# A change to a kernel

A Trainium2 kernel in Tile for eight cores. Each change is traced through the code before it is run; then its result is given, and at the end why.

## The inputs

From the reference program:

~~~python
D_MODEL = 1024
BATCH = 1
SEQ = 1024
DEPTH = 2
GRID_W = 64
CTX_LEN = 256
N_MIXERS = 2
EPS = 1e-6
D_RNN = 1024
RG_BLOCKS = 8
RG_BLOCK = D_RNN // RG_BLOCKS
CONV_W = 4
CONV_LEFT = 2
RG_C = 8.0
DA_HEADS = 8
DA_HEAD_DIM = D_MODEL // DA_HEADS // 2
ROPE_THETA = 10000.0
Q_BLOCK = 128
N_EXPERTS = 32
N_GROUPS = 4
EXPERTS_PER_GROUP = N_EXPERTS // N_GROUPS
TOP_K = 2
D_EXPERT = 512
MOE_BLOCK = 128
kernel_name = 'hybrid_rglru_diffattn_groupmoe_block'
_drawn_inputs = setup_float32
def setup_float32(seed: int = 0) -> dict:
    key = jax.random.key(0)
    ks = iter(jax.random.split(key, 40))
    f32 = jnp.float32
    nrm = lambda shape, sc: jax.random.normal(next(ks), shape, f32) * sc
    n_rg = (DEPTH + N_MIXERS - 1) // N_MIXERS
    n_da = DEPTH // N_MIXERS
    D = D_MODEL
    a8 = jax.random.uniform(next(ks), (n_rg, 2, D_RNN), f32, 0.9, 0.999)
    p = a8 ** (1.0 / RG_C)
    rg_lambda = jnp.log(p) - jnp.log1p(-p)
    return {
        'x': nrm((BATCH, SEQ, D), 1.0),
        'c': nrm((BATCH, D), 1.0),
        'ctx': nrm((BATCH, CTX_LEN, D), 1.0),
        'c_ctx': nrm((D,), 1.0),
        'w_mod': nrm((DEPTH, D, 6 * D), 0.5 * D ** -0.5),
        'b_mod': nrm((DEPTH, 6 * D), 0.02),
        'norm1_g': 1.0 + nrm((DEPTH, D), 0.05),
        'norm2_g': 1.0 + nrm((DEPTH, D), 0.05),
        'rg_w_in': nrm((n_rg, D, 2 * D_RNN), D ** -0.5),
        'rg_conv_w': nrm((n_rg, CONV_W, D_RNN), CONV_W ** -0.5),
        'rg_conv_b': nrm((n_rg, D_RNN), 0.02),
        'rg_gate_a_w': nrm((n_rg, 2, RG_BLOCKS, RG_BLOCK, RG_BLOCK), RG_BLOCK ** -0.5),
        'rg_gate_a_b': nrm((n_rg, 2, D_RNN), 0.02),
        'rg_gate_x_w': nrm((n_rg, 2, RG_BLOCKS, RG_BLOCK, RG_BLOCK), RG_BLOCK ** -0.5),
        'rg_gate_x_b': nrm((n_rg, 2, D_RNN), 0.02),
        'rg_lambda': rg_lambda,
        'rg_w_out': nrm((n_rg, D_RNN, D), D_RNN ** -0.5),
        'da_w_qkv': nrm((n_da, D, 3 * D), D ** -0.5),
        'da_lambda': nrm((n_da, 4, DA_HEAD_DIM), 0.1),
        'da_subln_g': 1.0 + nrm((n_da, 2 * DA_HEAD_DIM), 0.05),
        'da_w_o': nrm((n_da, D, D), D ** -0.5),
        'router_w': nrm((D, N_EXPERTS), D ** -0.5),
        'router_bias': nrm((N_EXPERTS,), 0.01),
        'moe_w_gate': nrm((DEPTH, N_EXPERTS, D, D_EXPERT), D ** -0.5),
        'moe_w_up': nrm((DEPTH, N_EXPERTS, D, D_EXPERT), D ** -0.5),
        'moe_w_down': nrm((DEPTH, N_EXPERTS, D_EXPERT, D), D_EXPERT ** -0.5),
        'final_g': 1.0 + nrm((D,), 0.05),
    }
def setup_float32(seed=0):
    import zlib
    import numpy as np
    out = dict(_drawn_inputs(seed))
    spreads = {}
    factors = {'rg_gate_a_b': 6.961, 'rg_gate_x_b': 4.724, 'da_subln_g': 4.146}
    for name, (base, spread) in spreads.items():
        noise = np.random.default_rng([zlib.crc32(name.encode()), seed]).standard_normal(out[name].shape)
        drawn = base * np.exp(spread * noise) if base else spread * noise
        out[name] = __import__('jax').numpy.asarray(drawn.astype(out[name].dtype))
    for name, factor in factors.items():
        out[name] = (out[name] * factor).astype(out[name].dtype)
    return out
def setup_inputs():
    return {k: jnp.asarray(v).astype(jnp.bfloat16) for k, v in setup_float32(0).items()}
~~~

## The kernel

This version passes the check below. Parts that the changes do not touch are left out, as marked.

~~~python
import math
import numpy as np
import ml_dtypes
import concourse.bass as bass
from concourse import mybir
BF = mybir.dt.bfloat16
F = mybir.dt.float32
HF = mybir.dt.float16
U32 = mybir.dt.uint32
I32 = mybir.dt.int32
A = mybir.ActivationFunctionType
O = mybir.AluOpType
X = mybir.AxisListType.X
RG = [list(range(8))]
R8 = ("core_a", "core_b", "hbm")
EPS = 1e-6
NOV = 9
NS = 3
def input_shard_spec():
    return {
        "w_mod": (None, None, R8),
        "b_mod": (None, R8),
        "rg_conv_w": (None, None, R8),
        "rg_conv_b": (None, R8),
        "rg_gate_a_w": (None, None, R8, None, None),
        "rg_gate_x_w": (None, None, R8, None, None),
        "rg_gate_a_b": (None, None, R8),
        "rg_gate_x_b": (None, None, R8),
        "rg_lambda": (None, None, R8),
    }
def rope_np():
# ... lines 32 to 38 left out
    for d in range(128):
        b, o = d // 32, d % 32
        if o < 16:
            rot[b * 32 + o + 16, d] = -1.0
        else:
            rot[b * 32 + o - 16, d] = 1.0
    return cs, rot
def kernel(tc, ins, outs):
# ... lines 47 to 49 left out
    V, S, G, T = nc.vector, nc.scalar, nc.gpsimd, nc.tensor
# ... lines 51 to 75 left out
    htab = [nc.dram_tensor("htab0", [1280, 1024], BF), nc.dram_tensor("htab1", [1024, 1024], BF)]
    yt_ = [nc.dram_tensor("ytab%d" % h, [1280, 512], BF) for h in range(2)]
    ytab = [[t_[:] for t_ in yt_], [t_[0:1024, :] for t_ in yt_]]
    def exch(outap, inap, kind, pat):
        with tc.collective(replica_groups=RG, shared_outs=[outap], sems=1) as cc:
            inc = cc.remote_dma_broadcast_einops(outap, inap, remote_sem=cc.sems[0], **{kind: pat})
            cc.wait_inc(cc.sems[0], inc, acquire=[outap])
    def pools(stack, **kw):
        g = tc.tile_pool(**kw)
        p = g.__enter__()
        stack.append(g)
        return p
    st = []
    P = pools(st, name="P", bufs=1)
    cbt = P.tile([128, 512], BF, name="cbt")
    nc.sync.dma_start(out=cbt[:], in_=cb[:])
    identb, trib, onesb, rotb = (cbt[:, i * 128:(i + 1) * 128] for i in range(4))
    identf = P.tile([128, 128], F, name="identf")
    ch = P.tile([128, 772], HF, name="ch")
    dmy = P.tile([128, 2], F, name="dmy")
    cm = P.tile([128, 128], F, name="cm")
# ... lines 97 to 100 left out
    vecT = P.tile([128, 96], F, name="vecT")
    mod = [P.tile([128, 48, 2], F, name="mod%d" % l) for l in range(2)]
    xo = P.tile([128, 8, 160], F, name="xo")
    rw = P.tile([128, 8, 32], BF, name="rw")
    rbias = P.tile([128, 32], BF, name="rbias")
    W0s, E_s = [], []
    EE_s = []
    EE = pools(EE_s, name="EE", bufs=1)
    Ep = pools(E_s, name="E", bufs=1, side="right")
    EPs = []
    PS = pools(EPs, name="PSE", bufs=2, space=bass.MemoryType.PSUM)
    EN = mybir.EngineType
    rows = Ep.tile([28, 128], BF, name="rows")
    rows2 = Ep.tile([53, 128], BF, name="rows2")
    onesf = Ep.tile([128, 128], F, name="onesf")
    upad = Ep.tile([128, 1286], BF, name="upad")
# ... lines 117 to 119 left out
    lv = Ep.tile([128, 4, 64], BF, name="lv")
    wmod = [EE.tile([128, 8, 768], BF, name="wmod", bufs=2) for _ in range(2)]
    xT = Ep.tile([128, 8, 1280], BF, name="xT", tag="xT")
    ssq = Ep.tile([128, 10], F, name="ssq")
    win = Ep.tile([128, 8, 256], BF, name="win")
    gw = Ep.tile([128, 4, 128], BF, name="gw")
    wout = Ep.tile([128, 8, 1024], BF, name="wout")
    zr = Ep.tile([128, 512], BF, name="zr")
    G.memset(zr[:], 0.0)
    xt_ = {}
    def load_mod(l):
        nc.sync.dma_start(out=wmod[l][:], in_=ins["w_mod"][l].rearrange("(k p) f -> p k f", p=128))
    def load_win(h):
        nc.sync.dma_start(out=win[:, :, h * 128:h * 128 + 128], in_=ins["rg_w_in"][0].rearrange("(k p) f -> p k f", p=128)[:, :, bass.ds(pid * 128 + 1024 * h, 128)])
    def load_x(t):
        xt_[t] = EE.tile([128, 1024], BF, name="xt", bufs=8)
        nc.sync.dma_start(out=xt_[t][:], in_=ins["x"][0, t * 128:(t + 1) * 128, :] if t < 8 else ins["ctx"][0, (t - 8) * 128:(t - 7) * 128, :])
    def proc_x(t, act):
        tp = PS.tile([128, 8, 128], BF, name="tpx", tag="tp")
        for k in range(8):
            T.transpose(tp[:, k, :], xt_[t][:, k * 128:(k + 1) * 128], identb)
        V.tensor_copy(xT[:, :, t * 128:(t + 1) * 128], tp[:])
        sq = EE.tile([128, 1024], BF, name="sq", bufs=2)
        if act:
            S.activation(sq[:], xt_[t][:], A.Square, accum_out=ssq[:, t:t + 1])
        else:
            V.scalar_tensor_tensor(sq[:], xt_[t][:], 1.0, xt_[t][:], op0=O.mult, op1=O.mult, accum_out=ssq[:, t:t + 1])
    CH = [(0, 512), (512, 512), (1024, 256)]
# ... lines 148 to 182 left out
    vps = PS.tile([128, 28], BF, name="vps", tag="tp")
# ... lines 184 to 189 left out
    sc_f = Ep.tile([128, 16], F, name="sc_f")
    S.activation(sc_f[:], cv, A.Silu)
    hl = Ep.tile([128, 8, 4], BF, name="hl")
# ... lines 193 to 196 left out
    sp4 = Ep.tile([128, 6], F, name="sp4")
    ls, sgl = vecT[:, 82:86], vecT[:, 86:87]
    vps2 = PS.tile([128, 53], BF, name="vps2", tag="tp")
# ... lines 200 to 202 left out
    lp = Ep.tile([128, 2, 64], F, name="lp")
# ... lines 204 to 209 left out
    gabh = Ep.tile([128, 4], F, name="gabh")
    V.tensor_scalar(gabh[:, 0:2], gab, 0.5, None, op0=O.mult)
    V.tensor_scalar(gabh[:, 2:4], gxb, 0.5, None, op0=O.mult)
    dg = Ep.tile([128, 4, 128], BF, name="dg")
# ... lines 214 to 216 left out
    def adaln(l):
        mp = PS.tile([128, 12, 2, 2], F, name="mp", tag="mm", bufs=4)
        for q in range(6):
            for k in range(8):
                T.matmul(mp[:, q].rearrange("p a b -> p (a b)"), wmod[l][:, k, q * 128:(q + 1) * 128], hl[:, k, :], start=(k == 0), stop=(k == 7))
        mown = Ep.tile([128, 6, 2], F, name="mown", bufs=2)
        V.tensor_tensor(mown[:], mp[:, 0:6, 0, :], bmodT[:, l * 6:(l + 1) * 6].unsqueeze(2).broadcast_to([128, 6, 2]), op=O.add)
        V.tensor_tensor(mown[:], mown[:], mp[:, 0:6, 1, :], op=O.add)
        exch(mod[l][:].rearrange("p (r q) c -> p r (q c)", r=8), mown[:].rearrange("p q c -> p (q c)"), "repeat", "R p f -> S p R f")
    def mv(l, m, cond):
        return mod[l][:, m * 8:(m + 1) * 8, cond]
    def gsc(pool, l, m, gv, cond, nm):
        t = pool.tile([128, 8], F, name=nm)
        V.scalar_tensor_tensor(t[:], mv(l, m, cond), 1.0, gv[:, l * 8:(l + 1) * 8], op0=O.add, op1=O.mult)
        return t
# ... lines 232 to 253 left out
    wsc = [Ep.tile([128, 8, 256], BF, name="wsc%d" % c, tag="wsc%d" % c) for c in range(2)]
    shl = Ep.tile([128, 8, 4], BF, name="shl")
# ... lines 256 to 259 left out
    for k in range(8):
        if k % 2 == 0:
            V.tensor_scalar(wsc[0][:, k, 128:256], win[:, k, 128:256], g1[0][:, k:k + 1], None, op0=O.mult)
        else:
            S.activation(wsc[0][:, k, 128:256], win[:, k, 128:256], A.Copy, scale=g1[0][:, k:k + 1])
    for c in (1, 0):
        for k in range(8):
            G.tensor_scalar(wsc[c][:, k, 0:128], win[:, k, 0:128], g1[c][:, k:k + 1], None, op0=O.mult)
    rsc = Ep.tile([128, 10], F, name="rsc")
# ... lines 269 to 272 left out
    rstd = Ep.tile([128, 1280], F, name="rstd", tag="rq")
    dgr = EE.tile([128, 10, 128], F, name="dgr")
    bp = PS.tile([128, 2, 4], F, name="bp", tag="bp", bufs=1)
    bia0 = Ep.tile([128, 2, 2], F, name="bia0")
    bia = Ep.tile([128, 2, 2], F, name="bia")
    def shift_bias(yu):
        for k in range(8):
            T.matmul(bp[:, yu, :], win[:, k, yu * 128:(yu + 1) * 128], shl[:, k, :], start=(k == 0), stop=(k == 7))
        V.tensor_copy(bia0[:, yu], bp[:, yu, 0:2])
        V.tensor_tensor(bia[:, yu], bia0[:, yu], bp[:, yu, 2:4], op=O.add)
    def diag_rstd(ci):
        o, n = CH[ci]
        t0, tn = o // 128, n // 128
        V.tensor_tensor(dgr[:, t0:t0 + tn], identf[:].unsqueeze(1).broadcast_to([128, tn, 128]), rsc[:, t0:t0 + tn].unsqueeze(2).broadcast_to([128, tn, 128]), op=O.mult)
    def row_rstd(ci):
        o, n = CH[ci]
        t0, tn = o // 128, n // 128
        rp = PS.tile([128, 512], F, name="rps", tag="tp")
        T.matmul(rp[:, 0:n], onesf[:], dgr[:, t0:t0 + tn].rearrange("p t c -> p (t c)"), start=True, stop=True)
        S.copy(rstd[:, o:o + n], rp[:, 0:n])
    uoff = [2, 514, 1029]
    ysb = Ep.tile([128, 1280], F, name="ysb")
    def proj(yu, ci):
        o, n = CH[ci]
        c = 1 if ci == 2 else 0
        mp = PS.tile([128, 512], F, name="yups", tag="mm", bufs=4)
        for k in range(8):
            T.matmul(mp[:, 0:n], wsc[c][:, k, yu * 128:(yu + 1) * 128], xT[:, k, o:o + n], start=(k == 0), stop=(k == 7))
        return mp
    def unnorm(yu, ci, mp):
        o, n = CH[ci]
        c = 1 if ci == 2 else 0
        V.tensor_tensor(ysb[:, o:o + n], mp[:, 0:n], rstd[:, o:o + n], op=O.mult)
        if yu:
            S.activation(upad[:, uoff[ci]:uoff[ci] + n], ysb[:, o:o + n], A.Identity, bias=bia[:, 1, c:c + 1])
    uc = Ep.tile([128, 1280], BF, name="uc")
    def conv(ci):
        o, n = CH[ci]
        mp = PS.tile([128, 512], F, name="cps", tag="mm", bufs=4)
        for k in range(4):
            a = uoff[ci] - 2 + k
            T.matmul(mp[:, 0:n], dg[:, k, :], upad[:, a:a + n], start=(k == 0), stop=(k == 3))
        S.activation(uc[:, o:o + n], mp[:, 0:n], A.Identity, bias=convb)
# ... lines 316 to 338 left out
    wg0 = W0.tile([128, 4, 8, 512], BF, name="wg0")
    wu0 = W0.tile([128, 4, 8, 512], BF, name="wu0")
    wd0 = W0.tile([128, 4, 4, 1024], BF, name="wd0")
    def load_w(w, j, l, src):
        return nc.sync.dma_start(out=w[:, j], in_=src[l, bass.ds(pid + 8 * j, 1)].rearrange("o (k p) f -> p (o k) f", p=128))
    wl = []
    def chain(i):
        if len(wl) >= 2:
            tc.add_manual_dep(i.ins, wl[-2].ins.name, mybir.DependencyInfo(mybir.DependencyClass.Sync, mybir.DependencyReason.DATA), reason="at most two large loads in flight")
        wl.append(i)
# ... lines 349 to 355 left out
    trs = [None, Ep.tile([128, 1280], F, name="tr1")]
    tis = [Ep.tile([128, 1280], F, name="ti%d" % d) for d in range(2)]
    ats = [None, Ep.tile([128, 1280], F, name="at1")]
    def gate(gi, d, tt):
        for ci in ((2, 0, 1), (2, 1, 0))[d]:
            o, n = CH[ci]
            mp = PS.tile([128, 512], F, name="gps", tag="mm", bufs=4)
            T.matmul(mp[:, 0:n], gw[:, gi * 2 + d, :], uc[:, o:o + n], start=True, stop=True)
            S.activation(tt[:, o:o + n], mp[:, 0:n], A.Tanh, bias=gabh[:, gi * 2 + d:gi * 2 + d + 1], scale=0.5)
    def decay(d):
        S.activation(ats[d][:], trs[d][:], A.Exp, bias=sp4[:, 4 + d:5 + d], scale=sp4[:, 4 + d:5 + d])
        S.activation(trs[d][:], trs[d][:], A.Tanh, bias=sp4[:, 2 + d:3 + d], scale=sp4[:, 2 + d:3 + d])
    def gated(d):
        V.scalar_tensor_tensor(tis[d][:], tis[d][:], 1.0, uc[:], op0=O.add, op1=O.mult)
# ... lines 370 to 373 left out
    big = Ep.tile([128, 4, 1280], F, name="hbig", tag="xT")
# ... lines 375 to 385 left out
    zT = Ep.tile([128, 8, 160], BF, name="zT", tag="wsc0")
    yg = Ep.tile([128, 1280], BF, name="yg", tag="rq")
# ... lines 388 to 394 left out
    at, b = ats[0], tis[0]
    for o, n in parts:
        G.tensor_tensor(b[:, o:o + n], b[:, o:o + n], trs[0][:, o:o + n], op=O.mult)
    at, b = ats[1], tis[1]
# ... lines 399 to 403 left out
    at, b = ats[0], tis[0]
    prev = 0.0
    for i, (o, n) in enumerate(parts):
        V.tensor_tensor_scan(h0[:, o:o + n], at[:, o:o + n], b[:, o:o + n], prev, O.mult, O.add)
        prev = h0[:, o + n - 1:o + n]
        E_ = V if i == 2 else G
        E_.tensor_tensor(h1[:, o:o + n], h0[:, o:o + n], h1[:, o:o + n], op=O.add)
        dst = zT[:, :, 128:160] if i == 0 else zT[:, 4 * (i - 1):4 * i, 0:128]
        s_ = 8 if i == 0 else 4
        E_.tensor_tensor(dst, h1[:, o:o + n].rearrange("p (s t) -> p s t", s=s_), yg[:, o:o + n].rearrange("p (s t) -> p s t", s=s_), op=O.mult)
    zo = Ep.tile([128, 8, 160], BF, name="zo", tag="wsc1")
    def warm(psp, tag, bufs, w, r, cnt, wp=None):
        if wp is None:
            wp = psp.tile([128, 512], F, name="warm", tag=tag, bufs=bufs)
        n_ = int(np.prod(r.shape[1:]))
        o_ = wp[:, 0:n_] if len(r.shape) == 2 else wp[:, 0:n_].rearrange("p (a b) -> p a b", b=r.shape[-1])
        for _ in range(cnt):
            T.matmul(o_, w, r, start=True, stop=True)
    warm(PS, "mm", 4, onesb, zT[:, 4:7].rearrange("p s t -> p (s t)"), 9)
    front.__exit__(None, None, None)
    exch(zo[:], zT[:], "rearrange", "R p S f -> S p R f")
    SEG = [(0, 128, 0), (128, 32, 1)]
    wqkv = P.tile([128, 8, 3, 128], BF, name="wqkv")
    rope = P.tile([128, 2, 1024], BF, name="rope")
    def mid0(t):
        for w in (wqkv[0:1, 0, 0, 0:1], rope[0:1, 0, 0:1]):
            G.tensor_copy(w, t)
        for i in range(3):
            nc.sync.dma_start(out=wqkv[:, :, i, :], in_=ins["da_w_qkv"][0].rearrange("(k p) f -> p k f", p=128)[:, :, bass.ds(pid * 128 + 1024 * i, 128)])
        nc.sync.dma_start(out=rope[:], in_=ccs[:].rearrange("p (a t) -> p a t", a=2))
    def residual(op_fn, l, m, segs, pool, psp, tag, bufs, pre, nxt=None):
        n = segs[-1][0] + segs[-1][1]
        rp = psp.tile([128, 160], F, name="rp", tag=tag, bufs=bufs)
        S.activation(dmy[:, 0:1], pre, A.Sqrt, bias=epst, scale=0.0)
        for kk in range(8):
# ... lines 439 to 441 left out
            sq = pool.tile([128, 160], BF, name="rsq", bufs=3)
            S.activation(sq[:, 0:n], xo[:, kk, 0:n], A.Square)
            T.matmul(rp[:, 0:n], onesb, sq[:, 0:n], start=(kk == 0), stop=(kk == 7))
        rs = P.tile([128, 160], F, name="rs", bufs=1)
        S.activation(rs[:, 0:n], rp[:, 0:n], A.Sqrt, bias=epst, scale=1.0 / 1024)
        ri = P.tile([128, 160], F, name="ri", bufs=1)
# ... lines 448 to 451 left out
    def mm_out(w, z, n, psp, tag, bufs):
        def fn(kk):
            op = psp.tile([128, 160], F, name="ops", tag=tag, bufs=bufs)
            for k in range(8):
                T.matmul(op[:, 0:n], w[:, k, kk * 128:(kk + 1) * 128], z[:, k, 0:n], start=(k == 0), stop=(k == 7))
            return op
        return fn
    def normmod(pool, rs, l, mshift, gv, segs, h):
        n = segs[-1][0] + segs[-1][1]
        t1 = pool.tile([128, 8, 160], F, name="nm_t1", tag="nm_t1")
        gsh = [(gsc(pool, l, mshift + 1, gv, c, "nm_g%d" % c), mv(l, mshift, c)) for (_, _, c) in segs]
        for hf in range(2):
            ks = slice(hf * 4, hf * 4 + 4)
            V.tensor_tensor(t1[:, ks, 0:n], xo[:, ks, 0:n], rs[:, 0:n].unsqueeze(1).broadcast_to([128, 4, n]), op=O.mult)
            for (o, nn, c) in segs:
                gs, sh = gsh[c]
                for k in range(hf * 4, hf * 4 + 4):
# ... lines 469 to 472 left out
                    elif k % 2 == 0:
                        S.activation(h[:, k, o:o + nn], t1[:, k, o:o + nn], A.Identity, bias=sh[:, k:k + 1], scale=gs[:, k:k + 1])
                    else:
                        G.tensor_scalar(h[:, k, o:o + nn], t1[:, k, o:o + nn], gs[:, k:k + 1], sh[:, k:k + 1], op0=O.mult, op1=O.add)
    def moe(l, rs, wg, wu, wd, side, mid=None):
        ctx = l == 0
        ns = 2 if ctx else 1
        n = 160 if ctx else 128
        segs = SEG[:ns]
        nt = 8 * ns
        w_ = slice(0, ns)
        ms, m2s, m3s = [], [], []
        M = pools(ms, name="M%d" % l, bufs=1, side=side)
        PM = pools(ms, name="PM%d" % l, bufs=1, space=bass.MemoryType.PSUM)
        gps = [PM.tile([128, 512], F, name="gp%d" % i) for i in range(2)]
        ups = [PM.tile([128, 512], F, name="up%d" % i) for i in range(2)]
        M2 = pools(m2s, name="MA%d" % l, bufs=1, side=side)
        h2 = M2.tile([128, 8, 160], F, name="h2f")
        h2b = M2.tile([128, 8, 128 * ns], BF, name="h2b")
        h2l = M2.tile([128, 8, 128 * ns], BF, name="h2l")
# ... lines 493 to 500 left out
        rowsb = M2.tile([128, 2, 1024], BF, name="rowsb")
        for si, (o, nn, c) in reversed(list(enumerate(segs))):
            tp = PM.tile([128, 8, 128], BF, name="tpr", tag="ty", bufs=3)
            for k in range(8):
                T.transpose(tp[0:nn, k, :], h2b[:, k, o:o + nn], identb)
            (V.tensor_copy if si else S.copy)(rowsb[0:nn, si, :].rearrange("p (k d) -> p k d", k=8), tp[0:nn])
        infa = M.tile([128, 8, 96], BF, name="infa")
        nw = ns + 1
        tab = htab[l][:].rearrange("(r t) f -> r t f", r=8)
        lg = PM.tile([128, 2, 32], F, name="lg", tag="mm")
        sg = M.tile([128, 2, 32], F, name="sg")
        ss = M.tile([128, 2, 32], F, name="ss")
        g8 = M.tile([128, 2, 4, 8], F, name="g8")
        gs4 = M.tile([128, 2, 4], F, name="gs4")
        gm = M.tile([128, 2], F, name="gm")
        m8 = M.tile([128, 2, 8], F, name="m8")
        e8 = M.tile([128, 2, 8], U32, name="e8")
        e8f = M.tile([128, 2, 2], F, name="e8f")
        oh = M.tile([128, 2, 2, 32], F, name="oh")
        msk = M.tile([128, 2, 32], BF, name="msk")
        info = M.tile([128, 3, 32], BF, name="info")
        with tc.collective(replica_groups=RG, shared_outs=[htab[l][:], infa[:]], sems=ns + 1) as cc:
            incs = [None, None]
            def send(si):
                o, nn, c = segs[si]
                incs[si] = cc.remote_dma_broadcast_einops(tab[:, o:o + nn, :], rowsb[0:nn, si, :], remote_sem=cc.sems[si], repeat="R p f -> S R p f")
# ... lines 527 to 541 left out
                                   -1e30, ss[:, w_].rearrange("p s (g e) -> p (s g) e", g=4), op0=O.mult, op1=O.add)
            for si in range(ns):
                V.max(m8[:, si], ss[:, si])
            for si in range(ns):
                V.max_index(e8[:, si], m8[:, si], ss[:, si])
            V.tensor_copy(e8f[:, w_], e8[:, w_, 0:2])
            V.tensor_tensor(oh[:, w_].rearrange("p s k e -> p (s k) e"), iota32.unsqueeze(1).broadcast_to([128, 2 * ns, 32]),
                            e8f[:, w_].rearrange("p s k -> p (s k)").unsqueeze(2).broadcast_to([128, 2 * ns, 32]), op=O.is_equal)
            V.tensor_tensor(msk[:, 0], oh[:, 0, 0], oh[:, 0, 1], op=O.add)
            if ctx:
                V.scalar_tensor_tensor(msk[:, 1], oh[:, 1, 0], 1.0, oh[:, 1, 1], op0=O.mult, op1=O.add)
                V.tensor_scalar(msk[:, 1], msk[:, 1], cm[:, 88:89], None, op0=O.mult)
            cps = PM.tile([128, 3, 32], F, name="cps", tag="mm")
            T.matmul(cps[:, 0, :], trib, msk[:, 0, :], start=True, stop=True)
            T.matmul(cps[:, ns, :], onesb, msk[:, 0, :], start=True, stop=not ctx)
            if ctx:
                T.matmul(cps[:, ns, :], onesb, msk[:, 1, :], start=False, stop=True)
                T.matmul(cps[:, 1, :], onesb, msk[:, 0, :], start=True, stop=False)
                T.matmul(cps[:, 1, :], trib, msk[:, 1, :], start=False, stop=True)
            V.tensor_tensor(info[:, w_], cps[:, w_], msk[:, w_], op=O.mult)
            V.tensor_copy(info[:, ns, :], cps[:, ns, :])
            inci = cc.remote_dma_broadcast_einops(infa[:, :, 0:32 * nw], info[:, 0:nw, :].rearrange("p a b -> p (a b)"), remote_sem=cc.sems[ns], repeat="R p f -> S p R f")
            send(0)
            cc.wait_inc(cc.sems[ns], inci, acquire=[infa[:]])
            for si in reversed(range(ns)):
                o, nn, c = segs[si]
                cc.wait_inc(cc.sems[si], incs[si], acquire=[tab[:, o:o + nn, :]])
        for g in reversed(m2s):
            g.__exit__(None, None, None)
        M3 = pools(m3s, name="MB%d" % l, bufs=1, side=side)
        w32 = M.tile([128, 2, 32], F, name="w32")
        w8 = M.tile([128, 2, 8], F, name="w8")
        w8b = M.tile([128, 2, 8], BF, name="w8b")
        wsum = M.tile([128, 2], F, name="wsum")
        V.tensor_tensor(w32[:, w_], oh[:, w_, 0], oh[:, w_, 1], op=O.add)
        V.tensor_tensor(w32[:, w_], w32[:, w_], sg[:, w_], op=O.mult)
        for si in range(ns):
            V.tensor_reduce(w8[:, si], w32[:, si].rearrange("p (g c) -> p c g", c=8), axis=X, op=O.add)
        V.tensor_reduce(wsum[:, w_], w8[:, w_], axis=X, op=O.add)
        V.reciprocal(wsum[:, w_], wsum[:, w_])
        V.tensor_tensor(w8b[:, w_], w8[:, w_], wsum[:, w_].unsqueeze(2).broadcast_to([128, ns, 8]), op=O.mult)
        ordered = tc.manual_schedule(engines={mybir.EngineType.DVE, mybir.EngineType.PE})
        ordered.__enter__()
        sel = M.tile([128, 8, nw, 4], F, name="sel")
        V.tensor_copy(sel[:], infa[:, :, 0:32 * nw].rearrange("p r (w j c) -> p r w j c", w=nw, c=8)[:, :, :, :, bass.ds(pid, 1)].rearrange("p r w j o -> p r w (j o)"))
        cnt = M.tile([128, 4, 8], F, name="cnt")
        V.tensor_copy(cnt[:], sel[:, :, ns, :].rearrange("p r j -> p j r"))
        inc = M.tile([128, 4, 8], F, name="inc")
        V.tensor_tensor_scan(inc[:].rearrange("p j r -> p (j r)"), segm, cnt[:].rearrange("p j r -> p (j r)"), 0.0, O.mult, O.add)
        exc = M.tile([128, 8, 4], F, name="exc")
        V.tensor_tensor(exc[:], inc[:].rearrange("p j r -> p r j"), cnt[:].rearrange("p j r -> p r j"), op=O.subtract)
        code = sel[:, :, 0:ns, :]
        pos = M.tile([128, nt, 4], F, name="pos")
        V.tensor_tensor(pos[:].rearrange("p (r w) j -> p r w j", w=ns), code, exc[:].unsqueeze(2).broadcast_to([128, 8, ns, 4]), op=O.add)
        on = M.tile([128, nt, 4], F, name="on")
        V.tensor_scalar(on[:].rearrange("p (r w) j -> p r (w j)", w=ns), code.rearrange("p r w j -> p r (w j)"), 0.5, None, op0=O.is_gt)
        lo = M.tile([128, nt, 4], F, name="lo")
        V.scalar_tensor_tensor(lo[:], pos[:], 128.5, on[:], op0=O.is_lt, op1=O.mult)
        pj = M.tile([128, nt, 4], F, name="pj")
        V.tensor_tensor(pj[:], pos[:], j128.unsqueeze(1).broadcast_to([128, nt, 4]), op=O.add)
        V.tensor_tensor(pj[:], pj[:], lo[:], op=O.mult)
        nt2 = 10 if ctx else 8
        def pack(src, nm):
            col = M.tile([128, nt2], F, name=nm)
            sv = src[:].rearrange("p (r w) j -> p r w j", w=ns)
            V.tensor_reduce(col[:, 0:8], sv[:, :, 0, :], axis=X, op=O.add)
            if ctx:
                cx = M.tile([128, 8], HF, name=nm + "c")
                with nc.allow_low_precision("slot numbers up to 1152 are exact in fp16"):
                    V.tensor_reduce(cx[:], sv[:, :, 1, :], axis=X, op=O.add)
                cp = PM.tile([128, 2], F, name=nm + "p", tag="mm")
                for q in range(4):
                    T.matmul(cp[:], shf[:, 96 - 32 * q:224 - 32 * q], cx[:].rearrange("p (g q) -> p q g", q=4)[:, q], start=(q == 0), stop=(q == 3))
                V.tensor_copy(col[:, 8:10], cp[:])
            return col
        slot = pack(pj, "slot")
        tcol = ch[:, 512:532] if ctx else ch[:, 532:548]
        def gather(gcol, tag="xg", bufs=3 + NS):
            xg = M3.tile([128, 1024], BF, name="xg", tag=tag, bufs=bufs)
            G.indirect_dma_start(out=xg[:], out_offset=None, in_=htab[l][:], in_offset=bass.IndirectOffsetOnAxis(ap=gcol, axis=0))
            return xg
        def trans(xg, dst, eng=V.tensor_copy):
            tp = PM.tile([128, 8, 128], BF, name="tpg", tag="ty", bufs=3)
            for k in range(8):
                T.transpose(tp[:, k, :], xg[:, k * 128:(k + 1) * 128], identb)
            eng(dst, tp[:])
        scat = [[], []]
        yrs = {}
        def down(lhs, scol, wdj, halves=(0, 1), last=False):
            for hf in halves:
                yr = M3.tile([128, 512], BF, name="yr", bufs=4)
                yp = PM.tile([128, 512], F, name="yp", tag="ty", bufs=3)
                for f in range(4):
                    T.matmul(yp[:], lhs(f), wdj(f, hf), start=(f == 0), stop=(f == 3))
                yrs["n"] = yrs.get("n", 0) + 1
                (S.copy if yrs["n"] % 2 else V.tensor_copy)(yr[:], yp[:])
                sc_ = G.indirect_dma_start(out=ytab[l][hf], out_offset=bass.IndirectOffsetOnAxis(ap=scol, axis=0), in_=yr[:], in_offset=None, oob_is_err=False)
                if not last:
                    for o_ in scat[hf]:
                        tc.declare_no_dep(sc_.ins, o_.ins.name, reason="the blocks' rows are disjoint")
                    scat[hf].append(sc_)
        def flat(ap):
            return ap.rearrange("p o f -> p (o f)")
        PEe, DVe = mybir.EngineType.PE, mybir.EngineType.DVE
        def onehot(col, w, nm):
            ips = PM.tile([128, 4, 2], F, name=nm, tag="mm")
            for t in range(nt2):
                oht = M.tile([128, 512], HF, name="oht", bufs=4)
                V.tensor_scalar(oht[:, 0:128 * w], iota512[:, 0:128 * w], col[:, t:t + 1], None, op0=O.is_equal)
                for j in range(w):
                    T.matmul(ips[:, j, :], oht[:, j * 128:(j + 1) * 128], tcol[:, 2 * t:2 * t + 2], start=(t == 0 and j == 0), stop=(t == nt2 - 1 and j == w - 1))
            isb = M.tile([128, 4, 2], F, name="isb", bufs=2)
            gi = M.tile([128, 4], U32, name="gi" + nm)
            V.tensor_copy(gi[:, 0:w], ips[:, 0:w, 0])
            V.tensor_copy(isb[:, 0:w], ips[:, 0:w])
            return isb, gi
        def scat_rows(isb, w, nm):
            tf = M.tile([128, 4], F, name="tf", bufs=2)
            V.tensor_scalar(tf[:, 0:w], isb[:, 0:w, 1], -8192.0, 8192.0, op0=O.mult, op1=O.add)
            V.tensor_tensor(tf[:, 0:w], tf[:, 0:w], isb[:, 0:w, 0], op=O.add)
            sci = M.tile([128, 4], U32, name="sci" + nm)
            V.tensor_copy(sci[:, 0:w], tf[:, 0:w])
            return sci
        def index(col, w, nm):
            isb, gi = onehot(col, w, nm)
            return gi, scat_rows(isb, w, nm)
        isb1, gi = onehot(slot, 4, "ips")
        xg = [gather(gi[:, j:j + 1]) for j in range(4)]
        ovt = M.tile([128, 4, 9], F, name="ovt")
        V.tensor_tensor(ovt[:], inc[:, :, 7:8].broadcast_to([128, 4, 9]), m128.unsqueeze(1).broadcast_to([128, 4, 9]), op=O.is_gt)
        ov = M.tile([128, 4], F, name="ov")
        V.tensor_reduce(ov[:], ovt[:], axis=X, op=O.add)
        oinc = M.tile([128, 4], F, name="oinc")
        V.tensor_tensor_scan(oinc[:], cm[:, 87:88].broadcast_to([128, 4]), ov[:], 0.0, O.mult, O.add)
        obase = M.tile([128, 4], F, name="obase")
        V.tensor_tensor(obase[:], oinc[:], ov[:], op=O.subtract)
        V.tensor_scalar(obase[:], obase[:], 128.0, -128.0, op0=O.mult, op1=O.add)
        V.tensor_tensor(on[:], on[:], lo[:], op=O.subtract)
        V.tensor_tensor(pos[:], pos[:], obase[:].unsqueeze(1).broadcast_to([128, nt, 4]), op=O.add)
        V.tensor_tensor(pos[:], pos[:], on[:], op=O.mult)
        ovs = pack(pos, "ovs")
        xgT = M3.tile([128, 8, 2048], BF, name="xgT", tag="xgT")
        hT = M3.tile([128, 4, 2048], BF, name="hT")
        isb2, g2 = onehot(ovs, NS, "ips2")
        xo2 = [gather(g2[:, i:i + 1]) for i in range(NS)]
        jt = M.tile([128, 9], F, name="jt")
        jt3 = M.tile([128, 3, 9], F, name="jt3")
        V.tensor_tensor(jt3[:], i9.unsqueeze(1).broadcast_to([128, 3, 9]), oinc[:, 0:3].unsqueeze(2).broadcast_to([128, 3, 9]), op=O.is_ge)
        V.tensor_reduce(jt[:], jt3[:].rearrange("p j i -> p i j"), axis=X, op=O.add)
        cti = M.tile([128, 24], I32, name="cti")
        V.tensor_copy(cti[:, 0:9], jt[:])
        V.tensor_copy(cti[:, 9:10], oinc[:, 3:4])
        nj = M.tile([128, 4], F, name="nj")
        ov128 = M.tile([128, 4], F, name="ov128")
        V.tensor_scalar(nj[:], obase[:], -1.0, 128.0 * NS - 128.0, op0=O.mult, op1=O.add)
        V.tensor_scalar(nj[:], nj[:], 0.0, None, op0=O.max)
        V.tensor_scalar(ov128[:], ov[:], 128.0, None, op0=O.mult)
        V.tensor_tensor(nj[:], nj[:], ov128[:], op=O.min)
        V.tensor_scalar(nj[:], nj[:], 128.0, None, op0=O.add)
        V.tensor_tensor(nj[:], nj[:], inc[:, :, 7], op=O.min)
        V.tensor_scalar(cti[:, 10:14], nj[:], 1.0, None, op0=O.max)
        V.tensor_scalar(ov128[:], ov128[:], -1.0, 512.0, op0=O.mult, op1=O.add)
        V.tensor_tensor(jt3[:], jt3[:], ov128[:, 0:3].unsqueeze(2).broadcast_to([128, 3, 9]), op=O.mult)
        V.tensor_reduce(jt[:], jt3[:].rearrange("p j i -> p i j"), axis=X, op=O.add)
        V.tensor_tensor(cti[:, 14:14 + NS], jt[:, 0:NS], cm[:, 90:90 + NS], op=O.add)
        sci = scat_rows(isb1, 4, "1")
        s2i = scat_rows(isb2, NS, "2")
        for t_ in gps + ups:
            S.activation(t_[:], iota512, A.Copy, scale=0.0)
        dw = M.tile([128, 8, 160], BF, name="dw")
        for si, (o, nn, c) in enumerate(segs):
            G.tensor_tensor(dw[0:nn, :, o:o + nn], identb[0:nn, 0:nn].unsqueeze(1).broadcast_to([nn, 8, nn]), w8b[0:nn, si].unsqueeze(2).broadcast_to([nn, 8, nn]), op=O.mult)
        for j in range(4):
            trans(xg[j], xgT[:, :, j * 512:j * 512 + 128], S.copy)
        warm(PM, "mm", 1, onesb, xgT[:, 0:4, 0:128], 10)
        ordered.__exit__(None, None, None)
        rd = nc.values_load_multi_w_load_instructions(cti[0:1, 14:14 + NS], engines=(DVe,), min_val=128, max_val=1920, skip_runtime_bounds_check_because="128 (i + 1) plus at most three times 512")[1]
        nvs = nc.values_load_multi_w_load_instructions(cti[0:1, 10:14], engines=(PEe,), min_val=1, max_val=512, skip_runtime_bounds_check_because="clamped to 1..128 (NS + 1) above")[1]
        srs = [nc.tensor.shape_register(j) for j in range(4)]
        nc.tensor.move_shape(srs, [[(1, nv)] for nv in nvs])
        nov = nc.values_load(cti[0:1, 9:10], min_val=0, max_val=9, skip_runtime_bounds_check_because="a sum of block counts that the token count bounds")
        with tc.If(nov > NS):
            with tc.For_i(NS, NOV) as it:
                ovi = M.tile([128, nt2], F, name="ovi")
                V.tensor_scalar(ovi[:], ovs[:], cm[:, bass.ds(it + 89, 1)], None, op0=O.subtract)
                jx = nc.values_load(cti[0:1, bass.ds(it, 1)], engines=(PEe,), min_val=0, max_val=3)
                g3, s3 = index(ovi, 1, "ips3")
                xgx = M3.tile([128, 8, 128], BF, name="xgx", tag="xgr", bufs=2)
                trans(gather(g3[:, 0:1], "xgr", 2), xgx[:])
                sgx = M3.tile([128, 4, 128], F, name="sgx", tag="sgm", bufs=2)
                hx = M3.tile([128, 4, 128], BF, name="hx")
                for w, ps in ((wg, gps[0]), (wu, ups[0])):
                    for f in range(4):
                        for k in range(8):
                            T.matmul(ps[:, f * 128:(f + 1) * 128], flat(w[:, bass.ds(jx, 1), k, f * 128:(f + 1) * 128]), xgx[:, k, :], start=(k == 0), stop=(k == 7))
                S.activation(sgx[:].rearrange("p a b -> p (a b)"), gps[0][:], A.Silu)
                V.tensor_tensor(hx[:].rearrange("p a b -> p (a b)"), sgx[:].rearrange("p a b -> p (a b)"), ups[0][:], op=O.mult)
                down(lambda f: hx[:, f, :], s3[:, 0:1], lambda f, hf: flat(wd[:, bass.ds(jx, 1), f, hf * 512:(hf + 1) * 512]), last=True)
        for i in range(NS):
            trans(xo2[i], xgT[:, :, bass.ds(rd[i], 128)])
        def gateup(j):
            for f in range(4):
                gp, up = gps[f % 2], ups[f % 2]
                for w, ps in ((wg, gp), (wu, up)):
                    for k in range(8):
                        T.matmul(ps[:].shape_from_register(srs[j]), w[:, j, k, f * 128:(f + 1) * 128], xgT[:, k, j * 512:(j + 1) * 512].shape_from_register(srs[j]), start=(k == 0), stop=(k == 7))
                sgm = M3.tile([128, 512], F, name="sgm", bufs=2)
                S.activation(sgm[:], gp[:], A.Silu)
                V.tensor_tensor(hT[:, f, j * 512:(j + 1) * 512], sgm[:], up[:], op=O.mult)
        def down_s(j, halves=(0, 1)):
            down(lambda f: hT[:, f, j * 512:j * 512 + 128], sci[:, j:j + 1], lambda f, hf: wd[:, j, f, hf * 512:(hf + 1) * 512], halves)
        hos = []
        for j in range(4):
            gateup(j)
            if j == 0 and mid:
                mid(hT[0:1, 0, 0:1])
            if j:
                down_s(j - 1, (0,))
        for i in range(NS):
            ho = M3.tile([128, 4, 128], BF, name="ho", bufs=NS)
            V.tensor_copy(ho[:], hT[:, :, bass.ds(rd[i], 128)])
            hos.append(ho)
        jr = nc.values_load_multi_w_load_instructions(cti[0:1, 0:NS], engines=(PEe,), min_val=0, max_val=3, skip_runtime_bounds_check_because="a count of three comparisons")[1]
        def tail(h):
            for j in range(4) if h else (3,):
                down_s(j, (h,))
            for i in range(NS):
                down(lambda f: hos[i][:, f, :], s2i[:, i:i + 1], lambda f, hf: flat(wd[:, bass.ds(jr[i], 1), f, hf * 512:(hf + 1) * 512]), (h,))
        yb = M3.tile([128, 2, 8, 1024], BF, name="yb", tag="xgT")
        with tc.collective(replica_groups=RG, shared_outs=[yb[:]], sems=2) as cc:
            ri = []
            for h in range(2):
                tail(h)
                yv = ytab[l][h].rearrange("(s t) f -> s t f", s=8)
                ri.append(sum(cc.remote_dma_broadcast_einops(yb[0:nn, si, :, h * 512:(h + 1) * 512], yv[:, o:o + nn, :], remote_sem=cc.sems[h], rearrange="R S p f -> S p R f")
                              for si, (o, nn, c) in enumerate(segs)))
            warm(PM, "mm", 1, onesb, hT[:, 3, 1536:2048], 22, gps[0])
            for h in range(2):
                cc.wait_inc(cc.sems[h], ri[h], acquire=[yb[0:nn, si, :, h * 512:(h + 1) * 512] for si, (o, nn, c) in enumerate(segs)])
        def comb(kd):
            if kd == 4:
                warm(PM, "mm", 1, onesb, hT[:, 3, 1536:2048], 8, gps[0])
            op = PM.tile([128, 160], F, name="cmb", tag="ty", bufs=3)
            for si, (o, nn, c) in enumerate(segs):
                for r in range(8):
                    T.matmul(op[:, o:o + nn], yb[0:nn, si, r, kd * 128:(kd + 1) * 128], dw[0:nn, r, o:o + nn], start=(r == 0), stop=(r == 7))
            return op
        rs2 = residual(comb, l, 5, segs, M, PM, "mm", 1, hos[NS - 1][:, 3, 127:128])
        for g in reversed(m3s):
            g.__exit__(None, None, None)
        for g in reversed(ms):
            g.__exit__(None, None, None)
        return rs2
    rs = residual(mm_out(wout, zo, 160, PS, "mm", 4), 0, 2, SEG, Ep, PS, "rp", 1, zT[:, 7, 0:1], A.Sigmoid)
    for g in reversed(EPs):
        g.__exit__(None, None, None)
    for g in reversed(E_s):
        g.__exit__(None, None, None)
    rs = moe(0, rs, wg0, wu0, wd0, "right", mid0)
    for g in reversed(W0s):
        g.__exit__(None, None, None)
    W1bs = []
    W1b = pools(W1bs, name="W1b", bufs=1, side="right")
    wg1 = W1b.tile([128, 4, 8, 512], BF, name="wg1")
    wu1 = W1b.tile([128, 4, 8, 512], BF, name="wu1")
    wd1 = W1b.tile([128, 4, 4, 1024], BF, name="wd1")
    at_s = []
    Ap = pools(at_s, name="A", bufs=1)
    PA = pools(at_s, name="PA", bufs=1, space=bass.MemoryType.PSUM)
    wo = Ap.tile([128, 8, 1024], BF, name="wo")
    h1 = Ap.tile([128, 8, 160], BF, name="h1")
    hT = Ap.tile([128, 2, 8, 4, 160], BF, name="hTall")
    normmod(Ap, rs, 1, 0, n1g, SEG, h1)
    with tc.collective(replica_groups=RG, shared_outs=[hT[:, 0], hT[:, 1]], sems=2) as cc:
        ri = [cc.remote_dma_broadcast_einops(hT[:, h].rearrange("p r k t -> p r (k t)"), h1[:, 4 * h:4 * h + 4].rearrange("p k t -> p (k t)"), remote_sem=cc.sems[h], repeat="R p f -> S p R f") for h in range(2)]
        for h in range(2):
            cc.wait_inc(cc.sems[h], ri[h], acquire=[hT[:, h]])
    G.tensor_copy(wo[0:1, 0, 0:1], hT[0:1, 1, 0, 0, 0:1])
    nc.sync.dma_start(out=wo[:], in_=ins["da_w_o"][0].rearrange("(k p) f -> p k f", p=128))
    qb = Ap.tile([128, 1024], BF, name="qb")
    kb = Ap.tile([128, 1024], BF, name="kb")
    qA = [Ap.tile([128, 1024], BF, name="qA%d" % i) for i in range(2)]
    kA = [Ap.tile([128, 1280], BF, name="kA%d" % i) for i in range(2)]
    zm = [Ap.tile([128, 128], BF, name="zm%d" % i, bufs=1) for i in range(4)]
    vt = Ap.tile([128, 10, 136], BF, name="vt")
    for i in range(2):
        oth = slice(64 - 64 * i, 128 - 64 * i)
        r0 = 64 - 64 * i
        V.memset(kA[i][oth, :], 0.0)
        V.memset(qA[i][oth, :], 0.0)
        V.memset(kA[i][r0:r0 + 1, :], 1.0)
        V.memset(zm[i][:], 0.0)
        V.memset(zm[i + 2][:], 0.0)
    V.memset(vt[:, :, 128:129], 1.0)
    KQ = [PA.tile([128, 512], F, name="qkps", tag="s", bufs=4) for _ in range(4)]
    CV = PA.tile([128, 4, 128], F, name="cvps", tag="st", bufs=2)
    VV = [PA.tile([128, 4, 128], F, name="vvps", tag="o", bufs=2) for _ in range(2)]
    def qkv_v(h, v2):
        for t in range(4):
            for k in range(4):
                T.matmul(VV[v2][:, t, :], hT[:, h, v2 * 4 + t, k, 0:128], wqkv[:, 4 * h + k, 2, :], start=(h == 0 and t == 0 and k == 0), stop=(h == 1 and t == 3 and k == 3))
    def qkv_c(h, hc):
        for k in range(4):
            for t in range(2):
                T.matmul(CV[:, t, :], wqkv[:, 4 * h + k, 1, :], hc[:, t, k, :], start=(h == 0 and k == 0 and t == 0), stop=False)
            for t in range(2):
                T.matmul(CV[:, 2 + t, :], hc[:, t, k, :], wqkv[:, 4 * h + k, 2, :], start=False, stop=(h == 1 and k == 3 and t == 1))
    warm(PA, "o", 2, onesb, h1[:, 0:3].rearrange("p k t -> p (k t)"), 11)
    for h in range(2):
        hc = Ap.tile([128, 2, 4, 128], BF, name="hc", bufs=2)
        for t in range(2):
            G.tensor_copy(hc[:, t].rearrange("p k (r t) -> p r k t", r=4), hT[:, h, t * 4:(t + 1) * 4, :, 128:160])
        for q4 in range(4):
            wi, c2 = (1, 1, 0, 0)[q4], q4 % 2
            for k in range(4):
                T.matmul(KQ[q4][:].rearrange("p (r t) -> p r t", r=4), wqkv[:, 4 * h + k, wi, :], hT[:, h, c2 * 4:(c2 + 1) * 4, k, 0:128], start=(h == 0 and k == 0), stop=(h == 1 and k == 3))
        if h == 0:
            for v2 in range(2):
                qkv_v(h, v2)
            qkv_c(h, hc)
    for q4 in range(4):
        dst, isq, o = (kb, False, q4 * 512) if q4 < 2 else (qb, True, (q4 - 2) * 512)
        S.activation(dst[:, o:o + 512], KQ[q4][:], A.Copy, scale=0.125 if isq else 1.0)
    for q4 in range(4):
        dst, fA, isq, o = (kb, kA, False, q4 * 512) if q4 < 2 else (qb, qA, True, (q4 - 2) * 512)
        mp = KQ[q4]
        rp = PA.tile([128, 512], F, name="rotps", tag="st", bufs=2)
# ... lines 869 to 871 left out
        t1 = Ap.tile([128, 512], F, name="rt1", bufs=2)
        t2 = Ap.tile([128, 512], F, name="rt2", bufs=2)
        V.scalar_tensor_tensor(t1[:], mp[:], 0.125 if isq else 1.0, rope[:, 0, o:o + 512], op0=O.mult, op1=O.mult)
        V.tensor_tensor(t2[:], rp[:], rope[:, 1, o:o + 512], op=O.mult)
        V.tensor_tensor(fA[0][0:64, o:o + 512], t1[0:64], t2[0:64], op=O.add)
# ... lines 877 to 884 left out
    ofa = Ap.tile([128, 8, 128], F, name="ofa", tag="nm_t1")
    s2 = Ap.tile([128, 8], F, name="s2")
    oT = Ap.tile([128, 8, 128], BF, name="oT")
    KC = [(0, 512), (512, 512), (1024, 256)]
    ops_, pTs = {}, {}
    def st_max(s):
        qt, i = s // 2, s % 2
        qs = slice(qt * 128, (qt + 1) * 128)
        own = slice(64 * i, 64 * i + 64)
        r0 = 64 - 64 * i
        mx = Ap.tile([128, 4], F, name="mx", bufs=4)
        for ci, (o, n) in enumerate(KC):
            sp = PA.tile([128, 512], F, name="sps", tag="s", bufs=4)
            T.matmul(sp[:, 0:n], qA[i][own, qs], kA[i][own, o:o + n], start=True, stop=True)
            V.tensor_reduce(mx[:, ci:ci + 1], sp[:, 0:n], axis=X, op=O.max)
        V.tensor_reduce(zm[s % 4][:, r0:r0 + 1], mx[:, 0:3], axis=X, op=O.max, negate=True)
    def st_row(s):
        qt, i = s // 2, s % 2
        r0 = 64 - 64 * i
        rp = PA.tile([128, 512], F, name="rowps", tag="s", bufs=4)
        T.matmul(rp[:, 0:128], zm[s % 4][:], identb, start=True, stop=True)
        S.copy(qA[i][r0:r0 + 1, qt * 128:(qt + 1) * 128], rp[r0:r0 + 1, 0:128])
    def st_exp(s):
        qt, i = s // 2, s % 2
        qs = slice(qt * 128, (qt + 1) * 128)
        pT = Ap.tile([128, 10, 128], BF, name="pT", bufs=3)
        for b0, bn in ((0, 4), (4, 4), (8, 2)):
            sp = PA.tile([128, 4, 128], F, name="stps", tag="st", bufs=2)
            for kt in range(bn):
                T.matmul(sp[:, kt, :], kA[i][:, (b0 + kt) * 128:(b0 + kt + 1) * 128], qA[i][:, qs], start=True, stop=True)
            S.activation(pT[:, b0:b0 + bn, :], sp[:, 0:bn, :], A.Exp)
        pTs[s] = pT
    def st_pv(s):
        qt, i = s // 2, s % 2
        if i == 0:
            ops_[qt] = PA.tile([128, 2, 256], F, name="op", tag="o", bufs=2)
# ... lines 921 to 923 left out
        if i == 1:
            rc = Ap.tile([128, 2], F, name="rc", bufs=2)
            V.reciprocal(rc[:], op[:, :, 128])
            V.tensor_scalar(rc[:, 1:2], rc[:, 1:2], ls[:, 3:4], None, op0=O.mult)
            of1 = Ap.tile([128, 128], F, name="of1", bufs=2)
            S.activation(of1[:], op[:, 1, 0:128], A.Copy, scale=rc[:, 1:2])
            V.scalar_tensor_tensor(ofa[:, qt, :], op[:, 0, 0:128], rc[:, 0:1], of1[:], op0=O.mult, op1=O.add)
            of2 = Ap.tile([128, 128], F, name="of2", bufs=2)
            S.activation(of2[:], ofa[:, qt, :], A.Square, accum_out=s2[:, qt:qt + 1])
    for s in range(19):
# ... lines 934 to 941 left out
        if s < 12:
            w1, src = ((wg1, ins["moe_w_gate"]), (wu1, ins["moe_w_up"]), (wd1, ins["moe_w_down"]))[s // 4]
            G.tensor_copy(w1[0:1, s % 4, 0, 0:1], qA[0][0:1, 0:1] if s < 2 else pTs[s - 2][0:1, 0, 0:1])
            load_w(w1, s % 4, 1, src)
    S.activation(s2[:], s2[:], A.Sqrt, bias=epst, scale=1.0 / 128)
    V.reciprocal(s2[:], s2[:])
    for qt in range(8):
        ob = Ap.tile([128, 128], BF, name="ob", bufs=3)
        V.tensor_scalar(ob[:], ofa[:, qt, :], s2[:, qt:qt + 1], None, op0=O.mult)
        tp = PA.tile([128, 2, 512], BF, name="otp", tag="s", bufs=4)
        T.transpose(tp[:, 0, 0:128], ob[:], identb)
        S.activation(oT[:, qt, :], tp[:, 0, 0:128], A.Copy, scale=sgl)
    oo = Ap.tile([128, 8, 128], BF, name="oo")
    exch(oo[:], oT[:], "rearrange", "R p S f -> S p R f")
    warm(PA, "s", 4, onesb, oT[:, 4:8].rearrange("p k t -> p (k t)"), 8)
    rs = residual(mm_out(wo, oo, 128, PA, "st", 2), 1, 2, SEG[:1], Ap, PA, "o", 2, oT[:, 7, 0:1], A.Sigmoid)
    for g in reversed(at_s):
# ... lines 959 to 962 left out
    PF = pools(fs, name="PF", bufs=2, space=bass.MemoryType.PSUM)
    t1 = Fp.tile([128, 8, 128], BF, name="ft1")
    fr = Fp.tile([128, 2, 512], BF, name="fr")
    fall = Fp.tile([128, 2, 8, 512], BF, name="fall")
    with tc.collective(replica_groups=RG, shared_outs=[fall[:]], sems=2) as cc:
        incs = []
        for hf in range(2):
            tp = PF.tile([128, 512], BF, name="ftp", tag="mm")
# ... lines 971 to 982 left out
~~~

## The check

Each version is built for the chip and then run in the instruction-level simulator with its race detector on. The run must end, and the outputs must be finite and agree with the reference within bounds. A version can fail by a data race, a semaphore race, a deadlock, NaN or inf, wrong values, a read of memory that it has not written, or a refusal by the build. The simulator fills memory that was never written with NaN and refuses most reads of bytes that still belong to an earlier tile. Tile gives a tile its slot at its first write; tiles of one tag take their slots in the order in which the code first writes them, while other ready work may be reordered; a deadlock over slots is found when the kernel is built.

## Change 1, to the kernel above

~~~diff
--- before.py
+++ after.py
@@ -616,7 +616,7 @@
             return col
         slot = pack(pj, "slot")
         tcol = ch[:, 512:532] if ctx else ch[:, 532:548]
-        def gather(gcol, tag="xg", bufs=3 + NS):
+        def gather(gcol, tag="xg", bufs=4 + NS):
             xg = M3.tile([128, 1024], BF, name="xg", tag=tag, bufs=bufs)
             G.indirect_dma_start(out=xg[:], out_offset=None, in_=htab[l][:], in_offset=bass.IndirectOffsetOnAxis(ap=gcol, axis=0))
             return xg
@@ -629,7 +629,7 @@
         yrs = {}
         def down(lhs, scol, wdj, halves=(0, 1), last=False):
             for hf in halves:
-                yr = M3.tile([128, 512], BF, name="yr", bufs=4)
+                yr = M3.tile([128, 512], BF, name="yr", tag="yrx" if last else "xg", bufs=2 if last else 4 + NS)
                 yp = PM.tile([128, 512], F, name="yp", tag="ty", bufs=3)
                 for f in range(4):
                     T.matmul(yp[:], lhs(f), wdj(f, hf), start=(f == 0), stop=(f == 3))
@@ -713,7 +713,7 @@
             G.tensor_tensor(dw[0:nn, :, o:o + nn], identb[0:nn, 0:nn].unsqueeze(1).broadcast_to([nn, 8, nn]), w8b[0:nn, si].unsqueeze(2).broadcast_to([nn, 8, nn]), op=O.mult)
         for j in range(4):
             trans(xg[j], xgT[:, :, j * 512:j * 512 + 128], S.copy)
-        warm(PM, "mm", 1, onesb, xgT[:, 0:4, 0:128], 10)
+        warm(PM, "mm", 1, onesb, xgT[:, 0:4, 0:128], 6)
         ordered.__exit__(None, None, None)
         rd = nc.values_load_multi_w_load_instructions(cti[0:1, 14:14 + NS], engines=(DVe,), min_val=128, max_val=1920, skip_runtime_bounds_check_because="128 (i + 1) plus at most three times 512")[1]
         nvs = nc.values_load_multi_w_load_instructions(cti[0:1, 10:14], engines=(PEe,), min_val=1, max_val=512, skip_runtime_bounds_check_because="clamped to 1..128 (NS + 1) above")[1]
@@ -775,12 +775,12 @@
                 yv = ytab[l][h].rearrange("(s t) f -> s t f", s=8)
                 ri.append(sum(cc.remote_dma_broadcast_einops(yb[0:nn, si, :, h * 512:(h + 1) * 512], yv[:, o:o + nn, :], remote_sem=cc.sems[h], rearrange="R S p f -> S p R f")
                               for si, (o, nn, c) in enumerate(segs)))
-            warm(PM, "mm", 1, onesb, hT[:, 3, 1536:2048], 22, gps[0])
+            warm(PM, "mm", 1, onesb, hT[:, 3, 1536:2048], 8, gps[0])
             for h in range(2):
                 cc.wait_inc(cc.sems[h], ri[h], acquire=[yb[0:nn, si, :, h * 512:(h + 1) * 512] for si, (o, nn, c) in enumerate(segs)])
         def comb(kd):
             if kd == 4:
-                warm(PM, "mm", 1, onesb, hT[:, 3, 1536:2048], 8, gps[0])
+                warm(PM, "mm", 1, onesb, yb[:, 0, 7, 0:512], 8, gps[0])
             op = PM.tile([128, 160], F, name="cmb", tag="ty", bufs=3)
             for si, (o, nn, c) in enumerate(segs):
                 for r in range(8):
~~~

### Trace

1. The diff, in order.
   - `gather`: default `bufs` goes from 3 + NS = 6 to 4 + NS = 7, tag "xg", pool M3.
   - `down`: `yr` (1024 bytes a partition) leaves its own four-slot tag. It takes tag "xg" with 7 slots, or tag "yrx" with 2 slots when `last`.
   - First `warm` after the transposes: 10 matmuls become 6, PSUM tag "mm".
   - `warm` inside the closing collective: 22 become 8, into `gps[0]`.
   - `warm` at `kd == 4`: moving operand `hT[:, 3, 1536:2048]` becomes `yb[:, 0, 7, 0:512]`, still into `gps[0]`.

2. Space in M3. Before: 6 × 2048 + 4 × 1024 = 12288 + 4096 = 16384 bytes. After: a tag's slot is as wide as its largest tile, so 7 × 2048 + 2 × 1024 = 14336 + 2048 = 16384. The sum is unchanged. Both users of "xg" ask for 7: default calls of `gather` and `4 + NS` in `down`. In the loop, `gather(g3[:, 0:1], "xgr", 2)` still names its own tag.

3. Order of first writes on tag "xg". `xg = [gather(gi[:, j:j + 1]) for j in range(4)]` takes slots 0 to 3. `xo2 = [gather(g2[:, i:i + 1]) for i in range(NS)]` takes 4 to 6. With six slots the seventh gather had to await the transposes of `xg[0]`; now it awaits no slot. Within manual scheduling on DVE and PE this removes a wait and adds none.

4. Does a `yr` take a slot whose tile is still to be read? Outside the loop, `down_s(0, (0,))` first runs at j = 1. Its `yr` number 0 takes slot 0, freed by `trans(xg[0], ...)`, which stands before the If. Numbers 1 and 2 take slots 1 and 2. `tail(0)` makes four more: number 3 on slot 3 and numbers 4 to 6 on the slots of `xo2[0..2]`. Those are freed by `trans(xo2[i], xgT[:, :, bass.ds(rd[i], 128)])`, written before `gateup(0)`. Nothing later reads `xg` or `xo2`. `tail(1)` makes numbers 7 to 13, which await the scatters of 0 to 6. Every wait points backward in the code, so no cycle forms.

5. Loop body. `down(..., last=True)` makes two `yr`, one for each half, on the two "yrx" slots. Were the loop still on "xg", its `yr` would await `xo2` transposes placed after the If; the separate tag prevents that. A next trip reuses the slots after the back edge, which is a full barrier.

6. More scatters may now be in flight: seven instead of four. Can `yv` be read before one lands? `declare_no_dep(sc_.ins, o_.ins.name, ...)` covers only scatter against scatter in one half. The broadcast's read of `ytab[l][h]` keeps its dependency on each scatter. That already had to hold for several unordered scatters when four slots existed, as numbers 3 to 6 could overlap. The rows are stated disjoint, by slot index, which the diff does not touch. Refilling a `yr` slot awaits its scatter's completion through the tile release. The DMA page of the Trainium skill says only the full semaphore count shows that data has landed; Tile generates that wait.

7. Is `yb[:, 0, 7, 0:512]` written in full? `yb` is [128, 2, 8, 1024]; segment 0 has nn = 128, so `yb[0:nn, si, :, h * 512:(h + 1) * 512]` with h = 0 fills all 128 partitions, all eight sources, columns 0 to 511. `cc.wait_inc(cc.sems[h], ri[h], acquire=[...])` acquires just that range. `comb(0)` to `comb(3)` read these bytes already, source 7 included. Segment 1, with 32 partitions only, is not touched.

8. Legality of that operand. Integer indices leave [128, 512]; `n_` = 512 and the two-dimensional branch gives `wp[:, 0:512]`, one fp32 bank. The operands are bf16 in SBUF. M3 closes after `residual`, so `yb` is still live. `gps[0]` has been read by Silu before the collective's warm and nothing reads it afterwards; `start=True` overwrites.

9. Shorter warms. Neither warm's output is read, and neither carries a hand-written wait, so 6 and 8 matmuls change timing only. `hT`, no longer read at `kd == 4`, is released at the in-collective warm or the last `down_s`.

10. Weighing. Space is equal, slot waits run backward, and the new operand is written and acquired. The riskiest access is `yr` writing a former gather slot, closed by the `trans(xo2[i], ...)` lines ahead of `gateup`. `residual` is partly left out, but its call of `comb` is not altered. The forecast is a pass.

Verdict before the run: it passes the check (chance of passing: 91 in 100).

### Result

The version passed the check.

## Why change 1 passed

A near version was refused by the build:

~~~text
ValueError: Not enough space for pool "MB0" with 79 kb per partition, max_allocated=0 in MemoryType.SB. There was 76.34375 kb per partition left
Pool allocated at kernel.py:85
~~~

From that version to this one:

~~~diff
--- before.py
+++ after.py
@@ -617,5 +617,5 @@
         slot = pack(pj, "slot")
         tcol = ch[:, 512:532] if ctx else ch[:, 532:548]
-        def gather(gcol, tag="xg", bufs=3 + NS):
+        def gather(gcol, tag="xg", bufs=4 + NS):
             xg = M3.tile([128, 1024], BF, name="xg", tag=tag, bufs=bufs)
             G.indirect_dma_start(out=xg[:], out_offset=None, in_=htab[l][:], in_offset=bass.IndirectOffsetOnAxis(ap=gcol, axis=0))
@@ -630,5 +630,5 @@
         def down(lhs, scol, wdj, halves=(0, 1), last=False):
             for hf in halves:
-                yr = M3.tile([128, 512], BF, name="yr", bufs=7)
+                yr = M3.tile([128, 512], BF, name="yr", tag="yrx" if last else "xg", bufs=2 if last else 4 + NS)
                 yp = PM.tile([128, 512], F, name="yp", tag="ty", bufs=3)
                 for f in range(4):
~~~

The easiest break is space in M3 (pool "MB0"). The rule, from the message, is that a pool must fit in the 76.34375 kb left. In Tile, a tag costs `bufs` times its largest tile.

Outside "xg" and `yr` the pool holds `xgT`/`yb` 32 KiB, `hT` 16, "xgr" 4, "sgm" 4, `hx` 1 and `ho` 3: 60 KiB. The near version adds 6 × 2048 + 7 × 1024 = 19456 bytes, 19 KiB. The total of 79 is the message's figure.

The changed line `tag="yrx" if last else "xg", bufs=2 if last else 4 + NS` lets seven `yr` share the gather slots: 7 × 2048 + 2 × 1024 = 16384 bytes. The total is 76 KiB, 352 bytes under the limit, and equal to the passing kernel's sum.

Sharing is safe in order: the seven gathers take the slots first. `trans(xg[j], ...)` and then `trans(xo2[i], ...)` finish with them in the code ahead of the `gateup` calls, so each later `yr` waits only on earlier work.

The new operand `yb[:, 0, 7, 0:512]` is covered by the `acquire=` list of `cc.wait_inc` for h = 0. That declaration makes this core's later read wait.

On a chip. No chip run of this version is shown, and a pass in the simulator leaves that open.

The trace in hindsight. The forecast was right. Step 2 decided it for space and step 4 for slot order; both recounts hold, including `yr` numbers 0 to 13 on seven slots. Step 2 never totalled the pool, so the 352-byte margin went unseen.

Step 5 is false in "its `yr` would await `xo2` transposes placed after the If". Seven gathers fill the seven slots, so the body's two `yr` would come next and could take the slots of `xg[0]` and `xg[1]`, whose transposes stand before the If.

The pass settles in the simulator the doubts of steps 6 and 7 about scatter landing and `yb`'s bytes. Step 10 leans on the partly left-out `residual` only for an unaltered call.

To carry over. When a tag's slots are multiplied or merged in a nearly full pool, total every tag in bytes as slots times largest tile. Then check that each earlier holder's last read stands before the new tile's first write, or at least does not wait on that write, directly or through other work.
